# A change to a kernel

A Trainium2 kernel in raw Bass. Each change is traced through the code before it is run; then its result is given, and at the end why.

## The inputs

From the reference program:

~~~python
D_MODEL = 1024
BATCH = 1
SEQ = 256
DEPTH = 1
HEAD_DIM = 64
SWA_Q_HEADS = 8
SWA_KV_HEADS = 2
SWA_GROUP = SWA_Q_HEADS // SWA_KV_HEADS
WINDOW = 128
FOX_HEADS = 4
MLA_HEADS = 4
MLA_Q_RANK = 256
MLA_KV_RANK = 128
MLA_NOPE_DIM = 64
MLA_ROPE_DIM = 32
MLA_V_DIM = 64
ROPE_THETA = 10000.0
REL_BUCKETS = 32
REL_MAX_DIST = 128
D_FF = 2816
CONV_WIDTH = 3
Q_BLOCK = 128
EPS = 1e-6
NEG_INF = -1e30
SWA_WIDTH = SWA_Q_HEADS * HEAD_DIM
FOX_WIDTH = FOX_HEADS * HEAD_DIM
MLA_WIDTH = MLA_HEADS * MLA_V_DIM
MIX_WIDTH = SWA_WIDTH + FOX_WIDTH + MLA_WIDTH
SWA_COLS = (SWA_Q_HEADS + 2 * SWA_KV_HEADS) * HEAD_DIM
FOX_COLS = 3 * FOX_HEADS * HEAD_DIM + FOX_HEADS
MLA_COLS = MLA_Q_RANK + MLA_KV_RANK + MLA_ROPE_DIM
IN_COLS = SWA_COLS + FOX_COLS + MLA_COLS
MLA_QK_DIM = MLA_NOPE_DIM + MLA_ROPE_DIM
GLA_HEADS = 4
GLA_DK = 64
GLA_DV = 128
GLA_KEY_W = GLA_HEADS * GLA_DK
GLA_VAL_W = GLA_HEADS * GLA_DV
GLA_GATE_RANK = 16
GLA_GATE_NORMALIZER = 16.0
GLA_CHUNK = 64
def setup_inputs(seed=0):
    out = dict(first_inputs(seed))
    for name, value in second_inputs(seed + 1).items():
        if name != "x":
            out[name + "_2"] = value
    return out
def setup_inputs(seed=0):
    import zlib
    import numpy as np
    out = dict(_drawn_inputs(seed))
    spreads = {}
    factors = {'swa_sinks': 3.383,
     'b_alpha_2': 4.084,
     'gla_norm_g_2': 3.243,
     'pool_scale_2': 3.422,
     'b_router_group_2': 17.685,
     'b_router_expert_2': 27.131,
     'norm2_g_2': 2.881}
    for name, (base, spread) in spreads.items():
        noise = np.random.default_rng([zlib.crc32(name.encode()), seed]).standard_normal(out[name].shape)
        drawn = base * np.exp(spread * noise) if base else spread * noise
        out[name] = __import__('jax').numpy.asarray(drawn.astype(out[name].dtype))
    for name, factor in factors.items():
        out[name] = (out[name] * factor).astype(out[name].dtype)
    return out
~~~

## The kernel

This version passes the check below. Parts that the changes do not touch are left out, as marked.

~~~python
import math
from contextlib import ExitStack
import numpy as np
import concourse.bass as bass
from concourse import mybir
from concourse.alu_op_type import AluOpType as ALU
P = 128
S = 256
TT = S // P
D = 1024
KD = D // P
HD = 64
SWA_HEADS, SWA_KV, FOX_HEADS, MLA_HEADS = 8, 2, 4, 4
# ... lines 14 to 22 left out
FF_CHUNKS = D_FF // FF_CHUNK
FF_TILES = D_FF // P
LATE = FF_CHUNKS - 3
EPS = 1e-6
# ... lines 27 to 36 left out
SLOTS = S * TOP_K
# ... lines 38 to 40 left out
MORE = S // CH - 1
# ... lines 42 to 49 stand in the diff
DEEP, EARLY, SPARE = 22, 6, 2
UNIT = 2048
TAIL = KV_RANK + ROPE + FOX_HEADS
FOX_K = HD + 33
SWA_ORDER = [0, 4, 1, 5, 2, 6, 3, 7]
U_PROJ = 0
U_WOUT = U_PROJ + 8
U_FFN = U_WOUT + 4
U_GLA = U_FFN + 3 * FF_CHUNKS
# ... lines 59 to 63 left out
LEFT = D // 2
# ... lines 65 to 68 left out
        self.at, self.size = {}, 0
    def add(self, name, n):
        self.at[name] = (self.size, self.size + n)
# ... lines 72 to 86 left out
RC = Columns()
# ... lines 88 to 90 left out
SC = Columns()
for _n, _w in (("uq", 2 * MLA_HEADS * MLA_QK), ("ukv", MLA_HEADS * (NOPE + HD)), ("w_alpha", GLA_KEY),
               ("pool_w", POOL_G * P), ("a_low", KD * GLA_RANK), ("router", KD * (GROUPS + EXPERTS)),
               ("router_b", GROUPS + EXPERTS)):
    SC.add(_n, _w)
# ... lines 96 to 104 stand in the diff
    def mark(self, instruction):
        instruction.then_inc(self.sem, 1)
# ... lines 107 to 112 left out
def build(nc, x_in, units_in, const_in, vec_in, rows_in, small_in, bias_in, out):
# ... lines 114 to 116 left out
    MUL, ADD, SUB, MAX, MIN, EQ, GT = ALU.mult, ALU.add, ALU.subtract, ALU.max, ALU.min, ALU.is_equal, ALU.is_gt
    ds = bass.ds
    mm = nc.tensor.matmul
    ctx = ExitStack()
    with ctx:
        def sb(name, shape, dt=fp32):
            return ctx.enter_context(nc.sbuf_tensor(name, shape, dt))
# ... lines 124 to 129 stand in the diff
        RWH, RWL = (sb(f"rank_w_{part}", [P, KD * GLA_RANK], f32r) for part in ("high", "low"))
        sb("early_spare", [P, UNIT - 2 * KD * GLA_RANK - CC["ones"].start])
        const = sb("const", [P, CC.size])
        vec = sb("vec", [P, VC.size])
        KEPT = RC["final"].start
        with nc.sbuf_tensor("rows", [P, KEPT], fp32) as rows:
            pass
        third_low = sb("third_low", [P, UNIT], f32r)
        with nc.sbuf_tensor("small_units", [P, 2, UNIT], fp32) as small_units:
# ... lines 139 to 151 stand in the diff
        with nc.sbuf_tensor("features_unit", [P, UNIT], fp32) as features_unit:
            pass
        sb("features_kept", [P, KD * S - 2 * KD * CH])
        junk = sb("junk", [P, D])
        ms = sb("ms", [P, len(NORM_PARTS), 8])
        rstd = sb("rstd", [P, len(NORM_PARTS), 8])
        mse = ms
        neghalf = sb("neghalf", [P, 8])
        IN_ARENA = DEEP - RING - EARLY - 3
        FFN_FLOAT32, EXPERTS_FLOAT32 = 6144, 7084
        ARENA = EXPERTS_FLOAT32 + TT * D + IN_ARENA * UNIT
# ... lines 163 to 165 left out
        psum = ctx.enter_context(nc.psum_tensor("psum", [P, 8, 512], fp32))
        with nc.sbuf_tensor("arena", [P, ARENA], fp32) as arena:
            pass
        with ExitStack() as space:
            def parts_tensor(name, shape):
                return [space.enter_context(nc.sbuf_tensor(f"{name}_{part}", [P, *shape], f32r))
                        for part in ("high", "low")]
            space.enter_context(nc.sbuf_tensor("ffn_float32", [P, FFN_FLOAT32], fp32))
            HTH, HTL = parts_tensor("ht", (KD, S))
            AFH, AFL = parts_tensor("af", (2, 2, S))
            FWH, FWL = parts_tensor("ffn_w", (2, UNIT))
        with ExitStack() as space:
# ... lines 178 to 183 stand in the diff
            def tile(self, *dims):
                n = math.prod(dims)
                v = self.space[:, self.at:self.at + n]
                self.at += n
                assert self.at <= self.space.shape[1], self.at
                if len(dims) == 1:
                    return v
                names = "abcd"[:len(dims)]
                return v.rearrange(f"p ({' '.join(names)}) -> p {' '.join(names)}",
                                   **{k: d for k, d in zip(names[1:], dims[1:])})
        def c_(name):
            return const[:, CC[name]]
        def v_(name, i):
            a = VC[name].start + i
            return vec[:, a:a + 1]
        def r_(name):
            return rows[:, RC[name]]
        def s_(name):
            return small[:, SC[name]]
        ident, ones, tri, stri, btri = c_("ident"), c_("ones"), c_("tri"), c_("stri"), c_("btri")
# ... lines 204 to 214 stand in the diff
        rot = A.tile(4, TT, (MLA_HEADS + 1) * HALF)
        FE = A.tile(TT, P)
# ... lines 217 to 228 stand in the diff
        AF = A.tile(2, 2, S)
        T2 = A.tile(TT, D)
# ... lines 231 to 236 left out
        A = Arena(arena[:, 0:FFN_FLOAT32])
        AL = A.tile(S)
        at = A.at
# ... lines 240 to 245 left out
        at = A.at
        QZ = A.tile(2, TT, 2, P)
        T1a, T1b = (arena[:, at + n * 2 * S:at + (n + 1) * 2 * S].rearrange("p (a b) -> p a b", a=2) for n in range(2))
        at = A.at
        PB = A.tile(POOL_G, PAD + S)
        YP = arena[:, at:at + POOL_G * S].rearrange("p (a b) -> p a b", a=POOL_G)
        A = Arena(arena[:, parts_end + 2 * 4 * S + 4 * UNIT:ARENA])
        SP = A.space[:, 0:KD * S].rearrange("p (a b) -> p a b", a=KD)
        V, ST = A.tile(TT, GLA_VAL), A.tile(TT, GLA_HEADS, P)
        A = Arena(ht_space)
        RS = A.space[:, 0:4 * S].rearrange("p (a b) -> p a b", a=4)
        SS, KET = A.tile(3, 2, S), A.tile(TT, GLA_KEY)
        A = Arena(hn_space)
# ... lines 259 to 261 left out
        A = Arena(rows_space)
        UP = A.tile(POOL_G, PAD + S)
        YPH, YPL = (third_low[:, n * 4 * S:(n + 1) * 4 * S].rearrange("p (a b) -> p a b", a=4) for n in range(2))
        A = Arena(arena[:, parts_end:parts_end + 2 * 4 * S])
        PA = A.tile(POOL_G, PAD + S)
        OTH, OTL = (v.rearrange("p a b c -> p (a b) c") for v in (AFH[:, :, :, :], AFL[:, :, :, :]))
        A = Arena()
# ... lines 269 to 282 left out
        with nc.sbuf_tensor("tables_ahead", [P, A.at], fp32):
# ... lines 284 to 286 left out
            with nc.sbuf_tensor("sums_kept", [P, 2 * D_EXP], fp32):
                with nc.sbuf_tensor("token_onehot", [P, 2, S], f32r) as W:
# ... lines 289 to 292 left out
        LIST = A.tile(3, TASKS)
# ... lines 294 to 297 left out
        A = Arena(ring[:, 5, :])
        MC, MS, MB, onesrow, PASS_OF, EXPERT_OF = (A.tile(NJ) for _ in range(6))
        MORE_TW, XWT = A.tile((MORE + 1) * 2 * EXPERTS), XW[:, 0]
        x_loaded, const_loaded, vec_loaded, rows_loaded, small_loaded = map(
            sem, ("x_loaded", "const_loaded", "vec_loaded", "rows_loaded", "small_loaded"))
        ident_loaded, second_loaded = sem("ident_loaded"), sem("second_loaded")
        unit_loaded = [sem(f"unit_loaded{i}") for i in range(RING)]
        kept_loaded = [sem(f"kept_loaded{i}") for i in range(6)]
        spare_loaded = [sem(f"spare_loaded{i}") for i in range(SPARE)]
        unit_used = sem("unit_used")
# ... lines 308 to 314 stand in the diff
            sem, ("lat_hn", "lat_tr", "lat_ct", "lat_up", "q_split", "qk_rot", "qk_tr", "qmt_sb", "kmt_sb"))
        fz_ready, flog_ready, flf_ready, ft_sb, fq_sb, fk_sb, fox_pads = map(
            sem, ("fz_ready", "flog_ready", "flf_ready", "ft_sb", "fq_sb", "fk_sb", "fox_pads"))
        group_tr, gt_dve, gt_act = map(sem, ("group_tr", "gt_dve", "gt_act"))
        s_done, s_read, mx_ready, exp_done, pt_done, pt_sb, pv_done, o_sb = map(
            sem, ("s_done", "s_read", "mx_ready", "exp_done", "pt_done", "pt_sb", "pv_done", "o_sb"))
        hi_ready, lo_ready, ht_hi, ht_lo, af_parts = map(sem, ("hi_ready", "lo_ready", "ht_hi", "ht_lo", "af_parts"))
# ... lines 322 to 346 left out
        last_down, last_hi, last_lo = sem("last_down"), sem("last_hi"), sem("last_lo")
# ... lines 348 to 353 stand in the diff
        slot_loaded = list(unit_loaded)
        loaded_ahead = [len(range(k, U_EXP, RING)) for k in range(RING)]
# ... lines 356 to 365 left out
        def unit(engine, n, i=0):
            if n < U_EXP:
                engine.wait_ge(unit_loaded[n % RING], 16 * (n // RING + 1) + 16 * i)
                return ring[:, n % RING, :]
            at = expert_slots[(n - U_EXP) % DEEP]
            engine.wait_ge(slot_loaded[at], 16 * (loaded_ahead[at] + (n - U_EXP) // DEEP + 1) + 16 * i)
            return slots[at]
        def splits(n):
            return n - U_FFN + 1
        def gate_of(e):
# ... lines 376 to 381 stand in the diff
            return n - 1 if n >= U_FFN + 2 else None
# ... lines 383 to 387 left out
        def split_lo(dve, n, i=0):
            dve.wait_ge(hi_ready, i * RING + splits(n))
            h, l = parts_slot(n)
            nc.vector.tensor_tensor(l, ring[:, n % RING, :], h.bitcast(fp32), SUB).then_inc(lo_ready, 1)
# ... lines 392 to 472 left out
        def _(pe):
            busy_with = HT[:, :, :].rearrange("p a b -> p (a b)")
            def stay_busy(count, bank=0, data=busy_with, n=512):
                for _ in range(count):
                    mm(psum[:, bank, 0:n], ident, data[:, 0:n], start=True, stop=True)
# ... lines 478 to 503 stand in the diff
                    if first and half == 0 and k % 2 == 0:
# ... lines 505 to 585 left out
            def group_transposes(k, bank, half=0):
                for tt in range(TT):
                    at = half * S + tt * P
                    last = nc.tensor.transpose(psum[:, bank, at:at + P], HN[:, tt, k * P:(k + 1) * P], ident)
                last.then_inc(group_tr, 1)
# ... lines 591 to 599 stand in the diff
# ... lines 600 to 685 left out
# ... lines 686 to 692 stand in the diff
# ... lines 693 to 695 left out
# ... lines 696 to 704 stand in the diff
# ... lines 705 to 716 left out
            out_quarter(0, w, 3).then_inc(unit_used, 1)
# ... lines 718 to 724 stand in the diff
# ... lines 725 to 732 left out
            out_quarter(1, w, 3).then_inc(unit_used, 1)
# ... lines 734 to 774 stand in the diff
                    for half in range(2):
# ... lines 776 to 783 left out
            def ffn_down(c, n0, i=0, ready=None, first=False, final=False):
# ... lines 785 to 789 left out
                for kk, tt, n in BY_BANKS if final else [(kk, tt, n) for kk, tt in BY_ROWS for n in range(2)]:
                    a = kk * D + n * 512
# ... lines 792 to 798 stand in the diff
# ... lines 799 to 1103 left out
        def _(act):
            step = Chain(act, act_steps)
            def mean_squares(event, parts, ready=None, dump=junk):
                assert len(parts) <= NORM_PARTS[event]
                at = D
                for n, part in enumerate(parts):
                    if ready is not None:
                        act.wait_ge(x_ready, ready + n)
                    if event == 0:
                        act.wait_ge((x_loaded, second_loaded)[n], 16)
                    size = part.free_size()
                    if at + size > D:
                        if event + n > 0:
                            act.wait_ge(squares_summed, parts_before(event) + n)
                        at = 0
# ... lines 1119 to 1158 stand in the diff
                if half == 1:
                    last.then_inc(hi_ready, 1)
            def take_transposes(stage, gain):
                for b in (1, 3):
# ... lines 1163 to 1165 left out
                    else:
                        for k in range(2):
                            last = nc.scalar.activation(HT[:, 2 * b + k, :], psum[:, b, k * S:(k + 1) * S], ACT.Copy,
                                                        scale=v_(gain, 2 * b + k))
                    last.then_inc(ht_act, 1)
# ... lines 1171 to 1177 stand in the diff
                act.wait_ge(mx_ready, s + 1)
# ... lines 1179 to 1190 left out
            def group_scale(event):
# ... lines 1192 to 1200 stand in the diff
            exps(0)
# ... lines 1202 to 1237 left out
            for tt in range(TT):
                last = copy(KMT[0:MLA_QK, :, tt * P:(tt + 1) * P],
# ... lines 1240 to 1248 stand in the diff
            act.wait_ge(fox_pads, 1)
# ... lines 1250 to 1252 left out
            for s in range(8, HEADS):
# ... lines 1254 to 1256 left out
                if s + 2 < HEADS:
# ... lines 1258 to 1269 stand in the diff
                for at, k in enumerate(K_ORDER):
                    b = k // 2
                    if k % 2 == 0:
                        act.wait_ge(tr_done, 4 * (stage - (stage >= 2)) + b + 1)
                    else:
# ... lines 1275 to 1281 stand in the diff
            def ffn(c, i=0):
                split_hi(act, U_FFN + 2 + 3 * c, i)
                act.wait_ge(unit_used, i * 6 + (U_FFN + 1 + 3 * c if c else U_FFN + 2))
# ... lines 1285 to 1329 left out
            act.wait_ge(unit_used, U_LATE + 5)
# ... lines 1331 to 1338 stand in the diff
            copy(AL[0:GLA_RANK, :], psum[0:GLA_RANK, 3, 0:S]).then_inc(al_sb, 1)
# ... lines 1340 to 1388 left out
            for j in range(4):
                act.wait_ge(merged, j + 1)
                copy(HTH[:, 2 * j:2 * j + 2, :], HT[:, 2 * j:2 * j + 2, :]).then_inc(merged_hi, 1)
                if j == 1:
                    split_hi(act, U_WOUT2)
# ... lines 1394 to 1402 stand in the diff
            for tt in range(TT):
                act.wait_ge(rstd_ready, roots_before(10) + tt + 1)
# ... lines 1405 to 1506 left out
        def _(pool):
            nc.gpsimd.memset(neghalf[:, :], -0.5).then_inc(pool_steps, 1)
            pool.wait_ge(pool_steps, 1)
            steps = 1
# ... lines 1511 to 1521 stand in the diff
# ... lines 1522 to 1527 left out
            with pool.Fori(0, FF_CHUNKS // 2) as i:
# ... lines 1529 to 1535 stand in the diff
            for n, (dst, src, g) in enumerate(((PA, UP, 0), (PB, PA, 1), (PA, PB, 2), (PB, PA, 3))):
# ... lines 1537 to 1549 left out
        def _(dve):
            step = Chain(dve, dve_steps)
            V_ = nc.vector
            tt_op, ts_op, stt = V_.tensor_tensor, V_.tensor_scalar, V_.scalar_tensor_tensor
            def add_eps(event):
                n = NORM_PARTS[event] // roots_of(event)
                for a in range(0, NORM_PARTS[event], n):
                    dve.wait_ge(squares_summed, parts_before(event) + a + n)
                    ts_op(mse[:, event, a:a + n], ms[:, event, a:a + n], EPS, None, ADD).then_inc(eps_added, 1)
            def roots_ready(event, n=None):
                dve.wait_ge(rstd_ready, roots_before(event) + (n or roots_of(event)))
# ... lines 1561 to 1569 stand in the diff
                    if gain is None:
                        last = V_.tensor_copy(HT[:, 2 * b:2 * b + 2, :], proj_bank(b))
                    else:
                        for k in range(2):
# ... lines 1574 to 1617 stand in the diff
                b = SM[:, s % NS, :]
                if s >= NS:
                    dve.wait_ge(pt_done, s - NS + 1)
# ... lines 1621 to 1640 left out
            def group_scale(event):
                add_eps(event)
# ... lines 1643 to 1650 stand in the diff
# ... lines 1651 to 1717 left out
            for tt in range(TT):
                last = V_.tensor_copy(QMT[0:MLA_QK, :, tt * P:(tt + 1) * P],
# ... lines 1720 to 1742 stand in the diff
                    stt(HTL[:, k, :], psum[:, 4 + k // 2, (k % 2) * S:(k % 2 + 1) * S], v_(gain, k),
                        HTH[:, k, :].bitcast(fp32), MUL, SUB).then_inc(ht_lo, 1)
# ... lines 1745 to 1792 left out
# ... lines 1793 to 1800 stand in the diff
# ... lines 1801 to 1906 left out
# ... lines 1907 to 1915 stand in the diff
            tt_op(X[:, 1, LEFT:], X[:, 1, LEFT:], psum[:, 7, :], ADD).then_inc(x_ready, 1)
# ... lines 1917 to 2189 left out
    mixed = np.concatenate([*(np.arange(h * HD, (h + 1) * HD) for h in SWA_ORDER), np.arange(a_width + F, D),
                            np.arange(a_width, a_width + F)])
# ... lines 2192 to 2197 left out
    q, k, v, r, low, pool, gg, gp = np.split(w, np.cumsum(widths)[:-1], axis=1)
# ... lines 2199 to 2204 left out
    pairs = np.concatenate([eg, eu], axis=2)
    halves = pairs.reshape(EXPERTS, 2, HALF_K, P, 2 * D_EXP).transpose(1, 0, 3, 2, 4).reshape(2, EXPERTS, P, UNIT)
# ... lines 2207 to 2210 left out
    for name, src in (("attn_pre", "attn_pre_norm"), ("group", "group_norm"), ("ffn_pre", "ffn_pre_norm"),
                      ("norm1", "norm1_g_2"), ("norm2", "norm2_g_2"), ("q_lat", "q_latent_norm"),
                      ("kv_lat", "kv_latent_norm"), ("pool_scale", "pool_scale_2"), ("gla", "gla_norm_g_2"),
                      ("conv", "conv_w"), ("conv_b", "conv_b")):
# ... lines 2215 to 2241 left out
~~~

## The check

Each version is built for the chip and then run in the instruction-level simulator with its race detector on. The run must end, and the outputs must be finite and agree with the reference within bounds. A version can fail by a data race, a semaphore race, a deadlock, NaN or inf, wrong values, a read of memory that it has not written, or a refusal by the build. The simulator fills memory that was never written with NaN and refuses most reads of bytes that still belong to an earlier tile.

## Change 1, to the kernel above

~~~diff
--- before.py
+++ after.py
@@ -42,8 +42,9 @@
 TASKS = SLOTS // CH
 D_EXP = 256
 HALF_K = KD // 2
-NORM_PARTS = (2, 4, 2, 2, 2, 2, 2, 2, 2, 8, 2, 1, 1)
+NORM_PARTS = (2, 4, 2, 2, 2, 4, 4, 4, 4, 8, 2, 1, 1)
 WHOLE = (2, 3, 4)
+BORDERS = (5, 6, 7, 8)
 FINAL = 11
 GROUP_SPANS = {2: slice(0, 512), 3: slice(512, 768), 4: slice(768, 1024)}
 RING = 6
@@ -96,9 +97,11 @@
 def parts_before(event):
     return sum(NORM_PARTS[:event])
 def roots_of(event):
-    return 2 if NORM_PARTS[event] == 2 and event not in WHOLE else 1
+    return 2 if event in BORDERS or NORM_PARTS[event] == 2 and event not in WHOLE else 1
 def roots_before(event):
     return sum(roots_of(e) for e in range(event))
+def eps_before(event):
+    return sum(roots_of(e) for e in range(event) if e not in (0, *BORDERS))
 class Chain:
     def __init__(self, engine, sem):
         self.engine, self.sem, self.n, self.extra = engine, sem, 0, 0
@@ -124,6 +127,8 @@
         def sem(name):
             return ctx.enter_context(nc.semaphore(name))
         ring = sb("ring", [P, RING, UNIT])
+        with nc.sbuf_tensor("first_odd", [P, 2, UNIT], f32r) as first_odd:
+            pass
         spare_units = sb("spare_units", [P, SPARE, UNIT])
         with nc.sbuf_tensor("early_unit", [P, UNIT], fp32) as early_unit:
             pass
@@ -139,13 +144,14 @@
             pass
         sb("rows_kept", [P, KEPT - UNIT])
         assert RC["ffn_post"].stop == UNIT
-        sb("small_spare", [P, 3 * UNIT - KEPT - SC["a_low"].stop])
+        small_spare = sb("small_spare", [P, 3 * UNIT - KEPT - SC["a_low"].stop])
         small = sb("small", [P, SC.size])
         X = sb("X", [P, TT, D])
         final_row = X[:, 0, :]
         with nc.sbuf_tensor("HN", [P, TT, D], fp32) as HN:
             pass
         third_high = sb("third_high", [P, UNIT], f32r)
+        DIAG = HN[:, 0, 0:TT * P].rearrange("p (a b) -> p a b", a=TT)
         with nc.sbuf_tensor("HT", [P, KD, S], fp32) as HT:
             pass
         XW = sb("xw", [P, 2, KD, CH])
@@ -178,6 +184,14 @@
             space.enter_context(nc.sbuf_tensor("experts_float32", [P, EXPERTS_FLOAT32], fp32))
             YH = space.enter_context(nc.sbuf_tensor("weighted", [P, 2, D], f32r))
             more_units = space.enter_context(nc.sbuf_tensor("more_units", [P, IN_ARENA, UNIT], fp32))
+        MIX_AT, TOKENS_AT = 6216, 17032
+        with ExitStack() as space:
+            space.enter_context(nc.sbuf_tensor("heads_float32", [P, MIX_AT], fp32))
+            MIXH, MIXL = parts_tensor("mixed", (KD, S))
+            space.enter_context(nc.sbuf_tensor("heads_float32_too", [P, TOKENS_AT - MIX_AT - 2 * KD * S], fp32))
+            first_even_high = space.enter_context(nc.sbuf_tensor("first_even_high", [P, UNIT], f32r))
+            space.enter_context(nc.sbuf_tensor("after_high", [P, ARENA - TOKENS_AT - 2 * UNIT], fp32))
+            first_even_low = space.enter_context(nc.sbuf_tensor("first_even_low", [P, UNIT], f32r))
         class Arena:
             def __init__(self, space=None):
                 self.at, self.space = 0, arena if space is None else space
@@ -204,11 +218,13 @@
         causal, iota = c_("causal"), c_("iota")
         A = Arena()
         bias = A.tile(SWA_HEADS, P + S)
+        QF, KF, VF = A.tile(FOX_HEADS, S), A.tile(FOX_HEADS, S), A.tile(TT, 256)
+        assert A.at <= MIX_AT
         QA, KA, VA = A.tile(4, S), A.tile(S), A.tile(TT, P)
-        QF, KF, VF = A.tile(FOX_HEADS, S), A.tile(FOX_HEADS, S), A.tile(TT, 256)
         CQ, CK = A.tile(TT, Q_RANK), A.tile(TT, 164)
         CQT, CKT = A.tile(2, S), A.tile(S)
         QM, KM = A.tile(TT, MLA_HEADS, MLA_QK), A.tile(TT, MLA_HEADS, MLA_QK)
+        assert A.at >= MIX_AT + 2 * KD * S
         VM = A.tile(TT, MLA_HEADS, HD)
         QMT, KMT = A.tile(MLA_HEADS, S), A.tile(MLA_HEADS, S)
         QR = A.tile(TT, MLA_HEADS + 1, ROPE)
@@ -217,12 +233,11 @@
         FT = FE.rearrange("p a b -> p (a b)")
         fz, fabs, fexp, flog = (A.tile(TT, FOX_HEADS) for _ in range(4))
         NS = 3
-        SM = A.tile(NS, P + S + 2)
+        SM = Arena(small_spare).tile(NS, P + S + 2)
         PT = A.tile(2, 3, P)
         O = A.tile(TT, D)
         nmax, psums, rsum = A.tile(HEADS, 2), A.tile(HEADS, 2), A.tile(HEADS, 2)
-        assert A.at <= ARENA - KD * S
-        MIXT = arena[:, ARENA - KD * S:ARENA].rearrange("p (a b) -> p a b", a=KD)
+        assert A.at <= TOKENS_AT
         A = Arena()
         U = A.tile(2, 4, S)
         G = A.tile(2, 2, S)
@@ -308,7 +323,7 @@
         squares_summed, eps_added, rstd_ready = map(sem, ("squares_summed", "eps_added", "rstd_ready"))
         hn_dve, hn_act, tr_done, ht_dve, ht_act = map(sem, ("hn_dve", "hn_act", "tr_done", "ht_dve", "ht_act"))
         x_ready, y_done, t2_ready = sem("x_ready"), sem("y_done"), sem("t2_ready")
-        half_done, half_squares = sem("half_done"), sem("half_squares")
+        half_done = sem("half_done")
         bias_loaded = sem("bias_loaded")
         evac_dve, evac_act = sem("evac_dve"), sem("evac_act")
         lat_hn, lat_tr, lat_ct, lat_up, q_split, qk_rot, qk_tr, qmt_sb, kmt_sb = map(
@@ -348,6 +363,7 @@
         more_done, more_back, last_rows, out_first, out_second, out_stored = map(
             sem, ("more_done", "more_back", "last_rows", "out_first", "out_second", "out_stored"))
         up_conv, pool_zero = sem("up_conv"), sem("pool_zero")
+        first_parts = sem("first_parts")
         dve_steps, act_steps, pool_steps = sem("dve_steps"), sem("act_steps"), sem("pool_steps")
         block = ctx.enter_context(nc.Block())
         slots = [ring[:, k, :] for k in range(RING)]
@@ -376,6 +392,10 @@
             return U_EXP if e == 0 else U_EXP - 1 + 3 * e
         def down_of(e):
             return UNITS - 1 if e == EXPERTS - 1 else U_EXP + 4 + 3 * e
+        BY_POOL = [*range(U_WOUT, U_FFN)]
+        FIRST_PIECES = 4
+        def first_slot(n):
+            return (first_odd[:, 0, :], first_odd[:, 1, :]) if n % 2 else (first_even_high[:, :], first_even_low[:, :])
         def parts_slot(n):
             return FWH[:, n % 2, :], FWL[:, n % 2, :]
         def slot_free_at(n):
@@ -478,26 +498,35 @@
             def transposes(stage):
                 for tt in range(TT):
                     if stage == 4:
-                        pe.wait_ge(x_ready, 7 + tt)
+                        pe.wait_ge(x_ready, 9 + tt)
                         late = 2 if tt == 1 else None
                     else:
                         late = None
                         pe.wait_ge(hn_dve, (2 * stage + 2 if stage else 1) + tt)
-                        if tt == 1:
-                            pe.wait_ge(hn_act, stage + 3 if stage else 1)
-                    src = X if stage == 4 else HN
                     for b in range(KD // 2):
                         if b == late:
-                            pe.wait_ge(x_ready, 9)
+                            pe.wait_ge(x_ready, 11)
                         for k in range(2):
                             at = k * S + tt * P
-                            last = nc.tensor.transpose(psum[:, (4 if stage in (2, 3) else 0) + b, at:at + P],
-                                                       src[:, tt, (2 * b + k) * P:(2 * b + k + 1) * P], ident)
+                            o = psum[:, (4 if stage in (2, 3) else 0) + b, at:at + P]
+                            x = X[:, tt, (2 * b + k) * P:(2 * b + k + 1) * P]
+                            if stage == 4:
+                                last = nc.tensor.transpose(o, x, ident)
+                            else:
+                                last = mm(o, x, DIAG[:, tt, :], start=True, stop=True)
                         if tt == 1:
                             last.then_inc(tr_done, 1)
             def ht_ready(stage, k):
                 times = {0: 1, 4: 3}[stage] + k // 4
                 pe.wait_ge(ht_act if k // 2 % 2 else ht_dve, times)
+            def by_parts(o, l, r, start, stop):
+                pairs = ((0, 0), (0, 1), (1, 0))[0:2 * len(l) - 1]
+                for a, b in pairs:
+                    last = mm(o, l[a], r[b], start=start and (a, b) == pairs[0], stop=stop and (a, b) == pairs[-1])
+                return last
+            def first_unit(n):
+                pe.wait_ge(first_parts, FIRST_PIECES * (BY_POOL.index(n) + 1))
+                return first_slot(n)
             def feature_quarter(bank, w, q, first=False):
                 half = q // 2
                 for k in range(4 * (q % 2), 4 * (q % 2) + 4):
@@ -591,9 +620,10 @@
             def out_quarter(j, w, q):
                 kk, tt = q // 2, 1 - q % 2
                 for n in range(2):
-                    last = mm(psum[:, 4 + 2 * tt + n, :], MIXT[:, 2 * j + kk, tt * P:(tt + 1) * P],
-                              w[:, kk * D + n * 512:kk * D + n * 512 + 512],
-                              start=j == 0 and kk == 0, stop=j == 3 and kk == 1)
+                    last = by_parts(psum[:, 4 + 2 * tt + n, :],
+                                    [v[:, 2 * j + kk, tt * P:(tt + 1) * P] for v in (MIXH, MIXL)],
+                                    [v[:, kk * D + n * 512:kk * D + n * 512 + 512] for v in w],
+                                    j == 0 and kk == 0, j == 3 and kk == 1)
                 return last
             key_value_unit(4, unit(pe, U_PROJ)).then_inc(unit_used, 1)
             w = unit(pe, U_PROJ + 1)
@@ -686,7 +716,7 @@
             feature_quarter(5, w, 0)
             feature_quarter(5, w, 1)
             pe.wait_ge(hn_dve, 3)
-            pe.wait_ge(hn_act, 2)
+            pe.wait_ge(hn_act, 1)
             pe.wait_ge(pt_sb, SWA_HEADS)
             for k in range(4):
                 group_transposes(k, (4, 2)[k // 2], k % 2)
@@ -696,9 +726,8 @@
             feature_quarter(5, w, 2)
             logits(9)
             feature_quarter(5, w, 3).then_inc(unit_used, 1)
-            pe.wait_ge(gt_dve, 1)
-            pe.wait_ge(gt_act, 1)
-            w = unit(pe, U_WOUT)
+            pe.wait_ge(gt_dve, 4)
+            w = first_unit(U_WOUT)
             out_quarter(0, w, 0)
             turn(8)
             logits(10)
@@ -718,7 +747,7 @@
             values(10)
             turn(11)
             logits(13)
-            w = unit(pe, U_WOUT + 1)
+            w = first_unit(U_WOUT + 1)
             out_quarter(1, w, 0)
             values(11)
             turn(12)
@@ -734,41 +763,36 @@
             values(14)
             turn(15)
             pe.wait_ge(hn_dve, 4)
-            pe.wait_ge(hn_act, 3)
+            pe.wait_ge(hn_act, 2)
             pe.wait_ge(s_read, HEADS)
             for k in range(2):
                 group_transposes(4 + k, k)
-            w = unit(pe, U_WOUT + 2)
+            w = first_unit(U_WOUT + 2)
             values(15)
-            pe.wait_ge(gt_dve, 2)
-            pe.wait_ge(gt_act, 2)
             for q in range(4):
+                if q % 2 == 0:
+                    pe.wait_ge(gt_dve, 5 + q // 2)
                 last = out_quarter(2, w, q)
             last.then_inc(unit_used, 1)
             pe.wait_ge(hn_dve, 5)
-            pe.wait_ge(hn_act, 4)
+            pe.wait_ge(hn_act, 3)
             for k in range(2):
                 group_transposes(6 + k, k)
-            w = unit(pe, U_WOUT + 3)
-            pe.wait_ge(gt_dve, 3)
-            pe.wait_ge(gt_act, 3)
-            out_quarter(3, w, 1)
-            out_quarter(3, w, 3).then_inc(half_done, 1)
-            for n in range(2):
-                for kk in range(2):
-                    last = mm(psum[:, 6 + n, :], MIXT[:, 6 + kk, P:2 * P], w[:, kk * D + n * 512:kk * D + n * 512 + 512],
-                              start=False, stop=kk == 1)
-                last.then_inc((half_done, unit_used)[n], 1)
+            w = first_unit(U_WOUT + 3)
+            for tt in range(TT):
+                for n in range(2):
+                    for kk in range(2):
+                        if tt == n == 0:
+                            pe.wait_ge(gt_dve, 7 + kk)
+                        last = by_parts(psum[:, 4 + 2 * tt + n, :],
+                                        [v[:, 6 + kk, tt * P:(tt + 1) * P] for v in (MIXH, MIXL)],
+                                        [v[:, kk * D + n * 512:kk * D + n * 512 + 512] for v in w], False, kk == 1)
+                    last.then_inc(unit_used if tt == n == 1 else half_done, 1)
             stay_busy(4)
             transposes(2)
             def parts(n, i=0):
                 pe.wait_ge(lo_ready, i * RING + splits(n))
                 return parts_slot(n)
-            def by_parts(o, l, r, start, stop):
-                pairs = ((0, 0), (0, 1), (1, 0))[0:2 * len(l) - 1]
-                for a, b in pairs:
-                    last = mm(o, l[a], r[b], start=start and (a, b) == pairs[0], stop=stop and (a, b) == pairs[-1])
-                return last
             def ffn_up(c, n0, i=0, first=False):
                 for g in range(2):
                     w = parts(n0 + g, i)
@@ -792,7 +816,7 @@
                     last = by_parts(psum[:, 4 + 2 * tt + n, :],
                                     [v[:, c % 2, kk, tt * P:(tt + 1) * P] for v in (AFH, AFL)],
                                     [v[:, a:a + 512] for v in w], first and kk == 0, final and kk == 1)
-                    if final and kk == 1 and (tt, n) in ((0, 1), (1, 0)):
+                    if final and kk == 1 and (tt, n) != (1, 1):
                         last.then_inc(half_done, 1)
                 last.then_inc(unit_used, 1)
             ffn_up(0, U_FFN, first=True)
@@ -1119,40 +1143,22 @@
                     nc.scalar.activation(dump[:, at:at + size], part, ACT.Square, scale=size ** -0.5,
                                          accum_out=ms[:, event, n:n + 1]).then_inc(squares_summed, 1)
                     at += size
-            def norm(event, ready=None):
-                mean_squares(event, [X[:, tt, :] for tt in range(TT)], ready)
-                scale_right(event)
-            def scale_right(event):
-                act.wait_ge(rstd_ready, roots_before(event) + 2)
-                right = slice(LEFT, D)
-                nc.scalar.activation(HN[:, 1, right], X[:, 1, right], ACT.Copy, scale=rstd[:, event, 1:2]).then_inc(hn_act, 1)
-            def branch_squares(event, done):
-                act.wait_ge(half_done, done + 1)
-                act.wait_ge(squares_summed, parts_before(event))
-                nc.scalar.activation(junk[:, :], psum[:, 4:6, :].rearrange("p a b -> p (a b)"), ACT.Square,
-                                     scale=D ** -0.5, accum_out=ms[:, event, 0:1]).then_inc(squares_summed, 1)
-                if event == 5:
-                    split_hi_half(U_FFN + 1, 0)
-                act.wait_ge(half_done, done + 2)
-                act.wait_ge(squares_summed, parts_before(event) + 1)
-                nc.scalar.activation(junk[:, 0:512], psum[:, 6, :], ACT.Square, scale=D ** -0.5,
-                                     accum_out=ms[:, event, 2:3]).then_inc(half_squares, 1)
+            def half_square(event, b, part):
+                act.wait_ge(squares_summed, parts_before(event) + max(b - 1, 0))
+                nc.scalar.activation(junk[:, b % 2 * LEFT:(b % 2 + 1) * LEFT], part, ACT.Square, scale=D ** -0.5,
+                                     accum_out=ms[:, event, b:b + 1]).then_inc(squares_summed, 1)
+            def branch_squares(event, border):
+                for b in range(3):
+                    act.wait_ge(half_done, 3 * border + b + 1)
+                    half_square(event, b, psum[:, 4 + b, :])
+                    if event == 5 and b == 1:
+                        split_hi_half(U_FFN + 1, 0)
                 act.wait_ge(unit_used, U_FFN if event == 5 else U_GLA)
-                nc.scalar.activation(junk[:, 512:D], psum[:, 7, :], ACT.Square, scale=D ** -0.5,
-                                     accum_out=ms[:, event, 1:2]).then_inc(squares_summed, 1)
-            def norm_in_halves(event, ready):
-                act.wait_ge(x_ready, ready)
-                act.wait_ge(squares_summed, parts_before(event))
-                nc.scalar.activation(junk[:, :], X[:, 0, :], ACT.Square, scale=D ** -0.5,
-                                     accum_out=ms[:, event, 0:1]).then_inc(squares_summed, 1)
-                act.wait_ge(x_ready, ready + 1)
-                act.wait_ge(squares_summed, parts_before(event) + 1)
-                nc.scalar.activation(junk[:, 0:LEFT], X[:, 1, 0:LEFT], ACT.Square, scale=D ** -0.5,
-                                     accum_out=ms[:, event, 2:3])
-                act.wait_ge(x_ready, ready + 2)
-                nc.scalar.activation(junk[:, LEFT:D], X[:, 1, LEFT:D], ACT.Square, scale=D ** -0.5,
-                                     accum_out=ms[:, event, 1:2]).then_inc(squares_summed, 1)
-                scale_right(event)
+                half_square(event, 3, psum[:, 7, :])
+            def norm_in_halves(event, border):
+                for b in range(4):
+                    act.wait_ge(x_ready, 4 * border + b + 1)
+                    half_square(event, b, X[:, b // 2, b % 2 * LEFT:(b % 2 + 1) * LEFT])
             def split_hi_half(n, half):
                 part = slice(half * UNIT // 2, (half + 1) * UNIT // 2)
                 last = copy(parts_slot(n)[0][:, part], unit(act, n)[:, part])
@@ -1171,7 +1177,7 @@
             def copy(out_, in_):
                 return nc.scalar.activation(out_, in_, ACT.Copy)
             act.dma_start(ident, const_in[:, CC["ident"]]).then_inc(ident_loaded, 16)
-            norm(0)
+            mean_squares(0, [X[:, tt, :] for tt in range(TT)])
             act.wait_ge(vec_loaded, 16)
             take_transposes(0, "attn_pre")
             def exps(s):
@@ -1192,9 +1198,10 @@
                 act.wait_ge(rstd_ready, roots_before(event + 1))
                 nc.scalar.activation(HN[:, 1, GROUP_SPANS[event]], O[:, 1, GROUP_SPANS[event]], ACT.Copy,
                                      scale=rstd[:, event, 1:2]).then_inc(hn_act, 1)
-            def group_gain(k, bank, half):
-                return nc.scalar.activation(MIXT[:, k, :], psum[:, bank, half * S:(half + 1) * S], ACT.Copy,
-                                            scale=v_("group", k))
+            def group_high(k, bank, half):
+                act.wait_ge(group_tr, k - k % 2 + 2 if k < 4 else k + 1)
+                nc.scalar.activation(MIXH[:, k, :], psum[:, bank, half * S:(half + 1) * S], ACT.Copy,
+                                     scale=v_("group", k)).then_inc(gt_act, 1)
             act.wait_ge(unit_used, U_PROJ + 1)
             copy(KA, psum[:, 4, 0:S])
             copy(VA, psum[:, 4, S:2 * S].rearrange("p (a b) -> p a b", a=TT)).then_inc(evac_act, 1)
@@ -1240,9 +1247,8 @@
                             psum[0:MLA_QK, 6 + tt, :].rearrange("p (h n) -> p h n", h=MLA_HEADS))
             last.then_inc(kmt_sb, 1)
             group_scale(2)
-            act.wait_ge(group_tr, 4)
-            group_gain(2, 2, 0)
-            group_gain(3, 2, 1).then_inc(gt_act, 1)
+            for k in range(4):
+                group_high(k, (4, 2)[k // 2], k % 2)
             exps(8)
             exps(9)
             act.wait_ge(unit_used, U_PROJ + 8)
@@ -1258,12 +1264,12 @@
                     exps(s + 2)
                 if s == 13:
                     group_scale(3)
-            act.wait_ge(group_tr, 6)
-            group_gain(5, 1, 0).then_inc(gt_act, 1)
+            for k in range(2):
+                group_high(4 + k, k, 0)
             group_squares(4, 4)
             group_scale(4)
-            act.wait_ge(group_tr, 8)
-            group_gain(7, 1, 0).then_inc(gt_act, 1)
+            for k in range(2):
+                group_high(6 + k, k, 0)
             split_hi(act, U_FFN)
             branch_squares(5, 0)
             def high_tokens(stage, gain):
@@ -1275,7 +1281,7 @@
                         act.wait_ge(ht_lo, (stage - 2) * KD + K_ORDER.index(k - 1) + 1)
                     nc.scalar.activation(HTH[:, k, :], psum[:, 4 + b, k % 2 * S:(k % 2 + 1) * S], ACT.Copy, scale=v_(gain, k)
                                          ).then_inc(ht_hi, 1)
-            norm_in_halves(6, 1)
+            norm_in_halves(6, 0)
             split_hi_half(U_FFN + 1, 1)
             high_tokens(2, "ffn_pre")
             c0, cb = VC["conv"].start, VC["conv_b"].start
@@ -1331,8 +1337,8 @@
             copy(AFH[:, LATE % 2], AF[:, LATE % 2]).then_inc(last_hi, 1)
             copy(RWH[:, :], s_("a_low")).then_inc(rank_hi, 1)
             split_hi(act, U_GLA)
-            branch_squares(7, 2)
-            norm_in_halves(8, 4)
+            branch_squares(7, 1)
+            norm_in_halves(8, 1)
             high_tokens(3, "norm1")
             split_hi(act, U_GLA + 1)
             act.wait_ge(al_done, 1)
@@ -1394,9 +1400,9 @@
                     split_hi(act, U_WOUT2 + 1)
             split_hi(act, U_WOUT2 + 2)
             split_hi(act, U_WOUT2 + 3)
-            mean_squares(10, [X[:, 0, :]], 7)
+            mean_squares(10, [X[:, 0, :]], 9)
             take_transposes(4, None)
-            act.wait_ge(x_ready, 9)
+            act.wait_ge(x_ready, 11)
             act.wait_ge(squares_summed, parts_before(10) + 1)
             nc.scalar.activation(junk[:, :], X[:, 1, :], ACT.Square, scale=D ** -0.5, accum_out=ms[:, 10, 1:2]
                                  ).then_inc(squares_summed, 1)
@@ -1511,11 +1517,53 @@
             def inverse_roots(event):
                 n = NORM_PARTS[event] // roots_of(event)
                 for k in range(roots_of(event)):
-                    pool.wait_ge(eps_added, roots_before(event) + k + 1)
+                    pool.wait_ge(eps_added, eps_before(event) + k + 1)
                     nc.gpsimd.tensor_tensor(rstd[:, event, k * n:(k + 1) * n], mse[:, event, k * n:(k + 1) * n],
                                             neghalf[:, 0:n], ALU.pow).then_inc(rstd_ready, 1)
-            for event in range(7):
-                inverse_roots(event)
+            def stepped(instruction):
+                nonlocal steps
+                instruction.then_inc(pool_steps, 1)
+                steps += 1
+                pool.wait_ge(pool_steps, steps)
+            def token_roots(event):
+                halves = NORM_PARTS[event] // TT
+                for tt in range(TT):
+                    at = halves * tt
+                    pool.wait_ge(squares_summed, parts_before(event) + at + 1)
+                    stepped(nc.gpsimd.tensor_scalar(mse[:, event, at:at + 1], ms[:, event, at:at + 1], EPS, None, ADD))
+                    if halves == 2:
+                        pool.wait_ge(squares_summed, parts_before(event) + at + 2)
+                        stepped(nc.gpsimd.tensor_tensor(mse[:, event, at + 1:at + 2], mse[:, event, at:at + 1],
+                                                        ms[:, event, at + 1:at + 2], ADD))
+                    nc.gpsimd.tensor_tensor(rstd[:, event, tt:tt + 1], mse[:, event, at + halves - 1:at + halves],
+                                            neghalf[:, 0:1], ALU.pow).then_inc(rstd_ready, 1)
+            def first_unit(n):
+                nonlocal steps
+                pool.wait_ge(unit_loaded[n % RING], 16 * (n // RING + 1))
+                if n >= BY_POOL[0] + 2:
+                    pool.wait_ge(unit_used, n - 1)
+                high, low = first_slot(n)
+                size = UNIT // FIRST_PIECES
+                for piece in range(FIRST_PIECES):
+                    at = slice(piece * size, (piece + 1) * size)
+                    nc.gpsimd.tensor_copy(high[:, at], ring[:, n % RING, at]).then_inc(pool_steps, 1)
+                for piece in range(FIRST_PIECES):
+                    at = slice(piece * size, (piece + 1) * size)
+                    pool.wait_ge(pool_steps, steps + piece + 1)
+                    nc.gpsimd.tensor_tensor(low[:, at], ring[:, n % RING, at], high[:, at].bitcast(fp32), SUB
+                                            ).then_inc(first_parts, 1)
+                steps += FIRST_PIECES
+            token_roots(0)
+            inverse_roots(1)
+            first_unit(U_WOUT)
+            first_unit(U_WOUT + 1)
+            inverse_roots(2)
+            first_unit(U_WOUT + 2)
+            inverse_roots(3)
+            first_unit(U_WOUT + 3)
+            inverse_roots(4)
+            for event in (5, 6):
+                token_roots(event)
             def activations(c, i=0):
                 pool.wait_ge(gelu_done, i * 2 + (c + 1))
                 pool.wait_ge(up_conv, i * 2 + (c + 1))
@@ -1529,7 +1577,7 @@
                 activations(0, i)
                 activations(1, i)
             for event in (7, 8):
-                inverse_roots(event)
+                token_roots(event)
             pool.wait_ge(pool_zero, 1)
             pool.wait_ge(pool_in, 2)
             t0 = PAD
@@ -1561,9 +1609,9 @@
             def add_eps_of(event, tt):
                 dve.wait_ge(squares_summed, parts_before(event) + tt + 1)
                 ts_op(mse[:, event, tt:tt + 1], ms[:, event, tt:tt + 1], EPS, None, ADD).then_inc(eps_added, 1)
-            def scale(event, tt, columns=slice(0, D)):
+            def diagonal(event, tt):
                 roots_ready(event, tt + 1)
-                ts_op(HN[:, tt, columns], X[:, tt, columns], rstd[:, event, tt:tt + 1], None, MUL).then_inc(hn_dve, 1)
+                ts_op(DIAG[:, tt, :], ident, rstd[:, event, tt:tt + 1], None, MUL).then_inc(hn_dve, 1)
             def take_transposes(stage, gain):
                 for b in (0, 2):
                     dve.wait_ge(tr_done, 4 * (stage - (stage >= 2)) + b + 1)
@@ -1574,44 +1622,41 @@
                             last = ts_op(HT[:, 2 * b + k, :], psum[:, b, k * S:(k + 1) * S], v_(gain, 2 * b + k), None,
                                          MUL)
                     last.then_inc(ht_dve, 1)
-            def add_halves(event):
-                dve.wait_ge(squares_summed, parts_before(event) + 2)
-                stt(mse[:, event, 1:2], ms[:, event, 1:2], EPS, ms[:, event, 2:3], ADD, ADD).then_inc(eps_added, 1)
-            def add_branch(event, row, done):
-                halves = (slice(0, LEFT), slice(LEFT, D))
-                def weighted(tt, columns, bank):
-                    tt_op(T2[:, tt, columns], bank, r_(row)[:, columns], MUL).then_inc(t2_ready, 1)
-                def added(tt, columns, ready):
-                    dve.wait_ge(t2_ready, done + ready)
+            def split_lo_half(n, half):
+                part = slice(half * UNIT // 2, (half + 1) * UNIT // 2)
+                dve.wait_ge(hi_ready, splits(n))
+                h, l = parts_slot(n)
+                last = tt_op(l[:, part], ring[:, n % RING, part], h[:, part].bitcast(fp32), SUB)
+                if half == 1:
+                    last.then_inc(lo_ready, 1)
+            def add_branch(event, row, border, n):
+                halves = [(tt, slice(half * LEFT, (half + 1) * LEFT)) for tt in range(TT) for half in range(2)]
+                def weighted(b):
+                    tt, columns = halves[b]
+                    dve.wait_ge(squares_summed, parts_before(event) + b + 1)
+                    tt_op(T2[:, tt, columns], psum[:, 4 + b, :], r_(row)[:, columns], MUL).then_inc(t2_ready, 1)
+                def added(b):
+                    tt, columns = halves[b]
+                    dve.wait_ge(t2_ready, 4 * border + b + 1)
                     roots_ready(event, tt + 1)
                     stt(X[:, tt, columns], T2[:, tt, columns], rstd[:, event, tt:tt + 1], X[:, tt, columns], MUL, ADD
                         ).then_inc(x_ready, 1)
-                add_eps_of(event, 0)
-                weighted(0, slice(0, D), psum[:, 4:6, :].rearrange("p a b -> p (a b)"))
-                added(0, slice(0, D), 1)
-                dve.wait_ge(half_squares, done // 3 + 1)
-                weighted(1, halves[0], psum[:, 6, :])
-                add_halves(event)
-                weighted(1, halves[1], psum[:, 7, :])
-                added(1, halves[0], 2)
-                add_eps_of(event + 1, 0)
-                added(1, halves[1], 3)
-                dve.wait_ge(x_ready, done + 1)
-                scale(event + 1, 0)
-                add_halves(event + 1)
-                dve.wait_ge(x_ready, done + 3)
-                scale(event + 1, 1, halves[0])
+                for tt in range(TT):
+                    for half in range(2):
+                        weighted(2 * tt + half)
+                    for half in range(2):
+                        added(2 * tt + half)
+                for tt in range(TT):
+                    diagonal(event + 1, tt)
+                    split_lo_half(n, tt)
             V_.memset(QF[HD:FOX_K], 0.0)
             V_.memset(KF[HD:FOX_K], 0.0)
             step(V_.memset(FE, 0.0))
             V_.memset(QF[FOX_K - 1:FOX_K], -HD ** 0.5)
             V_.memset(KF[HD:HD + 1], HD ** 0.5).then_inc(fox_pads, 1)
-            dve.wait_ge(x_loaded, 16)
-            add_eps_of(0, 0)
-            scale(0, 0)
-            dve.wait_ge(second_loaded, 16)
-            add_eps_of(0, 1)
-            scale(0, 1, slice(0, LEFT))
+            dve.wait_ge(ident_loaded, 16)
+            for tt in range(TT):
+                diagonal(0, tt)
             dve.wait_ge(vec_loaded, 16)
             take_transposes(0, "attn_pre")
             def maxima(s):
@@ -1643,8 +1688,10 @@
                 roots_ready(event)
                 ts_op(HN[:, 0, GROUP_SPANS[event]], O[:, 0, GROUP_SPANS[event]], rstd[:, event, 0:1], None, MUL
                       ).then_inc(hn_dve, 1)
-            def group_gain(k, bank, half):
-                return ts_op(MIXT[:, k, :], psum[:, bank, half * S:(half + 1) * S], v_("group", k), None, MUL)
+            def group_low(k, bank, half):
+                dve.wait_ge(gt_act, k - k % 2 + 2 if k < 4 else k + 1)
+                stt(MIXL[:, k, :], psum[:, bank, half * S:(half + 1) * S], v_("group", k), MIXH[:, k, :].bitcast(fp32),
+                    MUL, SUB).then_inc(gt_dve, 1)
             dve.wait_ge(unit_used, U_PROJ + 2)
             V_.tensor_copy(QA[:, 0:2, :], proj_bank(5)).then_inc(evac_dve, 1)
             dve.wait_ge(rows_loaded, 16)
@@ -1720,23 +1767,21 @@
                                       psum[0:MLA_QK, tt, :].rearrange("p (h n) -> p h n", h=MLA_HEADS))
             last.then_inc(qmt_sb, 1)
             group_scale(2)
-            dve.wait_ge(group_tr, 2)
-            group_gain(0, 4, 0)
-            group_gain(1, 4, 1).then_inc(gt_dve, 1)
+            for k in range(4):
+                group_low(k, (4, 2)[k // 2], k % 2)
             for s in range(8, 14):
                 maxima(s)
             take_outputs(2)
             maxima(14)
             group_scale(3)
             maxima(15)
-            dve.wait_ge(group_tr, 5)
-            group_gain(4, 0, 0).then_inc(gt_dve, 1)
+            for k in range(2):
+                group_low(4 + k, k, 0)
             take_outputs(3)
             group_scale(4)
-            dve.wait_ge(group_tr, 7)
-            group_gain(6, 0, 0).then_inc(gt_dve, 1)
-            split_lo(dve, U_FFN)
-            add_branch(5, "attn_post", 0)
+            for k in range(2):
+                group_low(6 + k, k, 0)
+            add_branch(5, "attn_post", 0, U_FFN)
             def low_tokens(done, gain):
                 for at, k in enumerate(K_ORDER):
                     dve.wait_ge(ht_hi, done + at + 1)
@@ -1793,8 +1838,7 @@
             tt_op(AFL[:, par], AF[:, par], AFH[:, par].bitcast(fp32), SUB).then_inc(last_lo, 1)
             dve.wait_ge(rank_hi, 1)
             tt_op(RWL[:, :], s_("a_low"), RWH[:, :].bitcast(fp32), SUB).then_inc(rank_lo, 1)
-            split_lo(dve, U_GLA)
-            add_branch(7, "ffn_post", 3)
+            add_branch(7, "ffn_post", 1, U_GLA)
             low_tokens(KD, "norm1")
             split_lo(dve, U_GLA + 1)
             V_.memset(QZ, 0.0)
@@ -1907,9 +1951,9 @@
             merged_low(3)
             for n in range(2, 4):
                 split_lo(dve, U_WOUT2 + n)
-            dve.wait_ge(half_done, 5)
+            dve.wait_ge(half_done, 7)
             tt_op(X[:, 0, :], X[:, 0, :], psum[:, 4:6, :].rearrange("p a b -> p (a b)"), ADD).then_inc(x_ready, 1)
-            dve.wait_ge(half_done, 6)
+            dve.wait_ge(half_done, 8)
             tt_op(X[:, 1, 0:LEFT], X[:, 1, 0:LEFT], psum[:, 6, :], ADD).then_inc(x_ready, 1)
             add_eps_of(10, 0)
             dve.wait_ge(unit_used, U_EXP)
~~~

### Trace

1. Hunks, in order.
 - `NORM_PARTS` gives events 5 to 8 four parts; `BORDERS` and `eps_before` are new, `roots_of` is changed.
 - `first_odd` [P,2,2048] f32r shares its address with `spare_units`; `small_spare` gets a name; `DIAG` lies in `HN[:, 0, 0:256]`.
 - A new arena layout adds `MIXH`/`MIXL`, `first_even_high` and `first_even_low`. QF/KF/VF move, SM moves to `small_spare`, MIXT goes.
 - `half_squares` goes; `first_parts`, `BY_POOL` and `first_slot` come.
 - PE: `transposes` becomes a matmul with DIAG, `out_quarter` goes by parts, and the `gt_dve`, `hn_act` and `half_done` counts change.
 - ACT: `half_square`, `branch_squares`, `norm_in_halves`, `group_high`.
 - Pool: `token_roots`, `first_unit`.
 - DVE: `diagonal`, `split_lo_half`, new `add_branch`, `group_low`; later half_done constants rise.

2. Arena sums, in floats per partition. Bias is 8·384 = 3072, QF and KF 1024 each, VF 512: 5632, under 6216. QA reaches 6656, KA 6912, VA 7168, CQ 7680, CK 8008, CQT 8520, CKT 8776, QM 9544, KM 10312. The assert wants at least 6216 + 4096 = 10312: equal, so it holds. VM ends at 10824, QMT and KMT at 12872, QR 13192, rot 13832, FE 14088, four gate tiles 14120, PT 14888, O 16936, three stat tiles 17032. `assert A.at <= TOKENS_AT` holds at equality, if no hidden tile intervenes. ARENA is 7084 + 2048 + 7·2048 = 23468; `after_high` has 2340, so `first_even_high` is 17032–19080 and `first_even_low` about 21420–23468. The sizes add up.

3. Does MIXH/MIXL overwrite live data? Bytes 6216–10312 cover most of QA, all of KA through KM. `group_high(0)` waits on group_tr 2, after all SWA outputs are in O, so QA, KA and VA are finished. It also follows the KMT copy, whose source is the PE transposes of KM. DVE's `group_low` follows the QMT copy and `gt_act`. The old tiles are dead.

4. What overlays the new tiles afterwards? HTH/HTL start at 6144 and end at 10240; `high_tokens(2)` waits on tr_done, behind every MIX matmul. FWH slot 0 is 12288–14336 (`split_hi(act, U_FFN)`): KMT, QR, rot, FE, finished with the last heads. FWH slot 1's first half, 14336–15360, covers PT and O; it follows half_done 2, behind gt_dve 8. FWL slot 0, 16384–18432, meets `first_even_high`, but DVE's `split_lo_half(U_FFN, ·)` follows weighted(3), hence unit_used 12.

5. Does `first_odd` meet a DMA into `spare_units`? It holds units 9 and 11 until unit_used 12. The loads on `spare_loaded` are in left-out lines, so their time cannot be judged. It stays the largest unseen risk.

6. SM needs 3·386 = 1158. `small_spare` is 6144 − KEPT − 2176, KEPT unprinted; the arena assert decides. SM is used only in the first attention part, while `small` beyond it feeds GLA later; the small_units load is left out.

7. Is the diagonal matmul right? `mm(o, x, DIAG[:, tt, :])` gives x.T @ diag(rstd): the scaled transpose, out [128,128], X and DIAG both fp32. hn_dve runs 1,2 for stage 0, 3,4,5 for groups, 6,7 for stage 2, 8,9 for stage 3: `2 * stage + 2` gives 6 and 8. hn_act now has only the groups: 1,2,3, as PE waits. Loaded X reaches PE through x_loaded or second_loaded, squares, rstd and hn_dve. DIAG overwrites HN columns that PE had transposed before gt_act, so the reuse is ordered.

8. Roots. `roots_of` gives 2,1,1,1,1,2,2,2,2. `eps_before` gives 0 for event 1, then 1,2,3, 4 for event 9 and 5 for event 10; DVE no longer raises eps_added for 0 and 5 to 8. In `token_roots(5)`, tt=1: at=2, waits on +3, adds EPS to column 2, waits on +4, sums into column 3, takes the power. Each dependent Pool step waits on pool_steps, which the Trainium skill requires across Q7 cores. Values agree: each half carries 1/1024.

9. Squares. half_square b=2 reuses junk half 0 and waits on parts_before + 1, b=3 on +2: exactly b−2 finished. PSUM: DVE's `weighted(b)` waits on squares_summed +b+1, so ACT has left bank 4+b; PE has left it by half_done 3·border+b+1 or unit_used. The Trainium skill makes ACT and DVE reads of one bank × quadrant collide; here they are serial.

10. Can stage 2 overwrite banks 4–7 early? diagonal(6, 0) comes after added(3), which waits on t2_ready 4, so all four bank reads are over before hn_dve 6.

11. Group transposes. k=0,1 share bank 4: `group_high` waits on group_tr 2, then 4 for bank 2; `group_low` waits on gt_act 2 and 4. Banks 0 and 1 for k=4,5 take k+1 each. PE refills them for k=6,7 after gt_dve 6, and `stay_busy` writes bank 0 after gt_dve 8. No pair of engines shares a bank at once.

12. Accumulation: `out_quarter(0, w, 0)` is kk=0, tt=1, banks 6,7 with start on the (0,0) pair only; q=1 opens 4,5. All later pairs add, j=3 included with start False. One group per bank.

13. Pool units: n=8 uses ring slot 2 and waits on 32; n=10 waits on unit_used 9, i.e. unit 8 done, n=11 on 10. Pieces copy at pool_steps steps+1..+4, each low waits on its own high. PE waits on first_parts 4, 8, 12, 16, so ring slots are freed only after Pool has read. Both operands are SBUF, legal for GpSimd; nothing printed forbids its f32r output.

14. Deadlock? Pool runs roots 2 after unit 9, roots 3 after unit 10 (needs unit 8 used, before turn(11)), roots 4 after unit 11 (needs unit 9 used, before values(14)). PE needs hn_dve 4 only after values(14) and hn_dve 5 after unit 10. No cycle. DVE's group_low(4) waits on ACT after its exps loop, which needs only maxima(15), issued earlier.

15. Counts: x_ready is 4+4, then 9,10,11, matching 9+tt and 11. half_done is 3+3, then 7,8; t2_ready 4·border. `split_lo_half` waits on hi_ready and raises lo_ready once, on the second half, as split_lo did.

16. Forecast: no fault follows from the printed lines. The riskiest new access is first_odd over spare_units, whose loads are unseen. Among printed accesses it is FWL slot 0 over first_even_high, closed by `dve.wait_ge(squares_summed, parts_before(event) + b + 1)` behind unit_used. A pass is expected.

Verdict before the run: it passes the check (chance of passing: 74 in 100).

### Result

The version passed the check. It also gave the right result on a Trainium2 chip.

## Why change 1 passed

A near version deadlocked:

~~~text
DeadlockException: Deadlock detected!
simulate(): machine quiescent with 25 timeline(s) still parked — deadlock:
  core 0 I-4469: parked on SemWait { wait: SyncWait { sync_type: semaphore, id: 149, ant_name: Some("ft_sb"), wait_mode: sem_ge_imm, wait_value: Some(1), wait_reg: None }, receive_overhead_ns: 4 }
  core 0 I-5997: parked on SemWait { wait: SyncWait { sync_type: semaphore, id: 123, ant_name: Some("eps_added"), wait_mode: sem_ge_imm, wait_value: Some(3), wait_reg: None }, receive_overhead_ns: 35 }
[cut]
~~~

From that version to this one:

~~~diff
--- before.py
+++ after.py
@@ -101,4 +101,6 @@
 def roots_before(event):
     return sum(roots_of(e) for e in range(event))
+def eps_before(event):
+    return sum(roots_of(e) for e in range(event) if e not in (0, *BORDERS))
 class Chain:
     def __init__(self, engine, sem):
@@ -1516,5 +1518,5 @@
                 n = NORM_PARTS[event] // roots_of(event)
                 for k in range(roots_of(event)):
-                    pool.wait_ge(eps_added, roots_before(event) + k + 1)
+                    pool.wait_ge(eps_added, eps_before(event) + k + 1)
                     nc.gpsimd.tensor_tensor(rstd[:, event, k * n:(k + 1) * n], mse[:, event, k * n:(k + 1) * n],
                                             neghalf[:, 0:n], ALU.pow).then_inc(rstd_ready, 1)
~~~

The easiest place to break was the count Pool waits for on `eps_added`. Before the change DVE raised it for every normed event, so `roots_before(event)` served for both `eps_added` and `rstd_ready`; for event 0 it was `add_eps_of(0, 0)` and `add_eps_of(0, 1)`. Now Pool adds EPS itself in `token_roots` for events 0 and 5 to 8, so those raises are gone, while `rstd_ready` still gets them. `eps_before` leaves them out with `if e not in (0, *BORDERS)`: it gives 0, 1, 2, 3 for events 1 to 4, then 4 for event 9 and 5 for event 10.

The near version kept `roots_before(event) + k + 1`. For event 1 that is 2 + 0 + 1 = 3, exactly the message's `eps_added`, `wait_value: Some(3)`; in the printed lines only Pool's `inverse_roots` waits on that semaphore. Events 1 and 2 raise at most one each. DVE cannot pass `roots_ready(event)` in `group_scale(2)`, which needs Pool's roots for events 1 and 2, so the third raise, from event 3, never comes. Whether DVE stops sooner, where event 1's root is used, lies in left-out lines. The `ft_sb` wait is likely downstream; the cut message does not name the pair.

The deciding rule comes from the code: a wait's constant must count only the increments still issued on that semaphore.

The trace in hindsight. Step 8 decided it: it counted `eps_before` per event and noted which raises DVE dropped.

Step 14, "which needs only maxima(15)", is false: that ACT loop also holds `if s == 13: group_scale(3)`, which waits on `rstd_ready` for event 3, issued by Pool after `first_unit(U_WOUT + 2)`.

Step 8, "which the Trainium skill requires across Q7 cores", misapplies the page: its rule concerns partitions a different core wrote, and these operands all start at partition 0.

Step 4's "KMT, QR, rot, FE" omits what also lies below 14336: the gate tiles, 14088 to 14120, and the start of PT.

Step 3's "Bytes 6216–10312 covers most of QA" is false twice: the numbers are floats per partition, and QA is 5632 to 6656, so only 440 of its 1024 floats are covered. The conclusion that the old tiles are dead does not depend on it.

Steps 2, 5 and 6 rested on left-out lines. The build settles the sums of 2 and 6; the simulator reported no race over `first_odd`.

To carry over. When some increments of a semaphore move to another engine or disappear, recount each wait on it from the increments that remain, and do not reuse a prefix sum that still fits a sibling semaphore.
